# Hybrid attention and state-space layer with product-key experts

A Trainium2 kernel in raw Bass, and a series of changes to it. Each change is traced through the code, then its result is given.

The kernel takes three tiles of 128 tokens through projections, convolution, attention, a state-space mixer, two layer norms and a product-key expert layer. Sync streams weight halves through four buffers, TensorE fills four V banks and two S banks of PSUM, and VectorE and ScalarE drain them; counted semaphores such as `sb_filled` and `sb_drained` order each fill against the drains before it. The expert work of one tile is cut into ticks, which TensorE, ScalarE and VectorE run at named places, mostly inside the mixer of the next tile, up to `steps.limit`. GpSimd gathers the expert rows for the ticks once `idx_ready` allows. VectorE orders its own dependent instructions through `Own`, which counts `dve_step` and waits in `settle`.

## The inputs

The reference program's inputs, by name, type and shape:

~~~text
x_prompt: float32 [1, 256, 1024]
x_sample: float32 [8, 16, 1024]
cache_k: float32 [1, 8, 128, 4, 64]
cache_v: float32 [1, 8, 128, 4, 64]
cache_kidx: float32 [1, 8, 128, 64]
state_conv: float32 [1, 8, 3, 3072]
state_ssm: float32 [1, 8, 32, 64, 128]
w_in: float32 [1, 1024, 9060]
b_gate: float32 [1, 2048]
conv_w: float32 [1, 4, 3072]
conv_b: float32 [1, 3072]
dt_bias: float32 [1, 32]
a_log: float32 [1, 32]
d_skip: float32 [1, 32]
ssm_norm_w: float32 [1, 2048]
w_attn_br: float32 [1, 1024, 1024]
w_ssm_br: float32 [1, 2048, 1024]
w_out: float32 [1, 1024, 1024]
ln1_g: float32 [1, 1024]
ln1_b: float32 [1, 1024]
peer_wq: float32 [1, 1024, 2048]
peer_keys1: float32 [1, 128, 128]
peer_keys2: float32 [1, 128, 128]
peer_u: float32 [1, 16384, 1024]
peer_v: float32 [1, 16384, 1024]
ln2_g: float32 [1, 1024]
ln2_b: float32 [1, 1024]
~~~

## The kernel

This version passes the check below. Parts that the changes do not touch are left out, as marked.

~~~python
from contextlib import ExitStack, contextmanager
import numpy as np
import concourse.bass as bass
from concourse import mybir
from concourse.alu_op_type import AluOpType as ALU
ACT = mybir.ActivationFunctionType
F32 = mybir.dt.float32
U32 = mybir.dt.uint32
AX_X = mybir.AxisListType.X
ds = bass.ds
P = 128
D = 1024
KC = D // P
TILES = 3
TOK = TILES * P
SEQ, DEC_B, DEC_S, PAST = 256, 8, 16, 128
HEADS, HD, KVH, REP = 16, 64, 4, 4
IH = 4
CHUNK = 64
TOPK_P, TOPK_S = 64, 36
DI, SH, G, N = 2048, 32, 4, 128
CONV, CW = 3072, 4
CC = CONV // P
PH, NK, PTOP = 8, 128, 16
ALPHA = 2.0 ** 0.25
EPS = 1e-5
NEG = -1e30
GONE = -3e38
LOG_SCALE = HD ** -0.5
O_K, O_V, O_QI, O_KI, O_WI = 1024, 1280, 1536, 1792, 1856
O_Z = 1860
O_XBC = O_Z + DI
O_DT = O_XBC + CONV
O_GATE = O_DT + SH
SEG = DEC_S + CW - 1
ROWS = DEC_B * (CW - 1) + CW + 1
VR, SR = 4, 2
WB = 2
RING = 3
SLOTS = RING * WB
BLOCKS = PH * PTOP // WB
TOTAL = TILES * BLOCKS
TICKS = TOTAL + 2
PARTS = 4
PART = BLOCKS // PARTS
DIAGS = 4
EARLY, CONVS, HALF = 2, CC // 4, KC // 2
LATE = 8
STATES, SOON = 8, 6
FILLS = 8
FILL_AT = dict(dt=(2,), keys=(1,), item1=(1,), item2=(1, 0))
TICKS_AT = dict(dt=(0,), z=(1, 0), gates=(1, 0), xbt=(2,), y=(2, 1), late=(2, 1), last=(2,))
LN2_AT = {2 * BLOCKS + 12: 0, 2 * BLOCKS + 24: 1}
TILE = (2, 0, 1)
# ... lines 55 to 95 left out
class Steps:
    def __init__(self, tick, limit, places):
        self.tick, self.limit, self.places, self.n, self.seen = tick, limit, places, 0, []
    def run(self, times):
        for _ in range(times):
            if self.n < self.limit:
                self.tick(self.n)
                self.n += 1
    def at(self, place):
        share = self.places(place)
        self.run(share[self.seen.count(place) % len(share)])
        self.seen.append(place)
def tick_places(place):
    return TICKS_AT.get(place, (1,))
def fill_places(place):
    return FILL_AT.get(place, (0,))
class Count:
    def __init__(self, sem, start=0, step=1):
        self.sem, self.n, self.step = sem, start, step
    def give(self, ins):
        ins.then_inc(self.sem, self.step)
        self.n += 1
        return ins
    def take(self, eng):
        self.n += 1
        eng.wait_ge(self.sem, self.n * self.step)
    def upto(self, eng):
        eng.wait_ge(self.sem, self.n * self.step)
class Own:
    def __init__(self, eng, sem):
        self.eng, self.step = eng, Count(sem)
        self.last = self.step
    def __call__(self, ins, signal=None):
        self.last = self.step if signal is None else signal
        return self.last.give(ins)
    def settle(self):
        self.last.upto(self.eng)
class Pass:
    def __init__(self, n):
        self.n, self.t, self.streams, self.first = n, TILE[n], TILE[n] == 2, n == 0
        self.nrow = DEC_B * (CW - 1) if self.streams else CW - 1
        self.raw = DEC_B * SEG if self.streams else CW - 1 + P
        self.keys = 2 * P if self.t else P
def build(nc, a, out, where):
    ctx = ExitStack()
    with ctx:
        def sb(name, words, dt=F32):
            return ctx.enter_context(nc.sbuf_tensor(name, [P, words], dt))
        def sem(name):
            return ctx.enter_context(nc.semaphore(name))
        cst = sb("cst", a["table"].shape[1])
        def const(name):
            at, shape = where[name]
            v = cst[:, at:at + int(np.prod(shape))]
            if len(shape) == 2:
                v = v.rearrange("p (a b) -> p a b", a=shape[0])
            return v
# ... lines 153 to 161 left out
        LAY, CARRY, PEER = 18688, 3656, 2 * SLOTS * D
        KEPT = TILES * D + 2 * TILES * P + 256 + P + DIAGS * WB * 64 + 512
        BIG = sb("BIG", LAY + CARRY + PEER + KEPT)
        big = [0]
        def take(words):
            v = BIG[:, big[0]:big[0] + words]
            big[0] += words
            return v
        xT = take(KC * P).rearrange("p (k t) -> p k t", k=KC)
        C, YD, B, Z, GX, W = take(CC * P), take(3584), take(2048), take(2048), take(2048), take(4864)
# ... lines 172 to 178 left out
        H = [take(D) for _ in range(TILES)]
# ... lines 180 to 252 left out
        room = [None]
        def tiny(words, dt=F32):
            r = room[0]
            v = r[0][:, r[1]:r[1] + words]
            r[1] += words
            assert r[1] <= r[0].shape[1], r[1]
            return v if dt is F32 else v.bitcast(dt)
        room[0] = [YD[:, 2048:3584], 0]
        v16 = tiny(256).rearrange("p (c k) -> p c k", c=16)
        i16 = tiny(256, U32).rearrange("p (c k) -> p c k", c=16)
        f16 = tiny(256).rearrange("p (c k) -> p c k", c=16)
        ts16 = tiny(128).rearrange("p (h k) -> p h k", h=PH)
        pos, phi = tiny(128, U32), tiny(128, U32)
        phf, e1, e2 = tiny(128), tiny(128), tiny(128)
        room[0] = [small[:, :], 0]
        s8 = tiny(8)
        dtr, dtv, dta, dtu, dtw, av = (tiny(SH) for _ in range(6))
        acs, ex = tiny(2 * SH), tiny(3 * SH)
        negA = tiny(SH)
        dec = tiny(128).rearrange("p (c b) -> p c b", c=16)
        m8 = tiny(8)
        nmx, sums, rec = tiny(8), tiny(8), tiny(8)
        ms, rstd = tiny(8), tiny(8)
        norms = [(tiny(12), tiny(2), tiny(2)) for _ in range(2)]
        dots, gl, w8 = ([tiny(WB) for _ in range(2)] for _ in range(3))
        psum = [ctx.enter_context(nc.psum_tensor(f"bank{i}", [P, 512], F32)) for i in range(8)]
        acc = psum[6:8]
        const_in, rows_in, par_in, wdt_in, bg_in = (sem(s) for s in ("const_in", "rows_in", "par_in", "wdt_in", "bg_in"))
        w_in_sem = [sem(f"wbuf{i}_loaded") for i in range(4)]
        vb_filled, vb_drained = sem("v_bank_filled"), sem("v_bank_drained")
        sb_filled, sb_drained = sem("s_bank_filled"), sem("s_bank_drained")
        dve_step = sem("dve_step")
        fill_done, fill_kept = sem("sample_fill_done"), sem("sample_fill_kept")
        conv_done, silu_done, tails_ready = sem("conv_done"), sem("silu_done"), sem("tails_ready")
        rope_done, cache_in = sem("rope_done"), sem("cache_in")
        x_in, tails_out, kv_out, x2_in, ln1_in = ([sem(f"{s}{n}") for n in range(TILES)]
# ... lines 289 to 325 left out
        def _(sp):
            def load_x(q, dst, done):
                src = a["x_sample"].rearrange("b s n -> (b s) n") if q.streams else a["x_prompt"][0][q.t * P:(q.t + 1) * P]
                sp.dma_start(dst, src).then_inc(done, 16)
            def wtile(w, at, n=512):
                return w[:, at:at + n].rearrange("(k p) n -> p k n", p=P)
            w_in = a["w_in"][0]
            free = [None] * 4
            count, halves = [0], [0]
            def load(source, released):
                for h in range(2):
                    b = count[0] % 4
                    count[0] += 1
                    if free[b] is not None:
                        sp.wait_ge(*free[b])
                    sp.dma_start(wbuf[b], source[:, HALF * h:HALF * h + HALF, :]).then_inc(w_in_sem[b], 16)
                    if h == 1 and released is not None:
                        free[b] = released
                    else:
                        halves[0] += 1
                        free[b] = (half_used, halves[0])
            old = a["state_ssm"][0].rearrange("b (c h) q n -> c (h q) b n", h=2)
            new = out["s_ssm"][0].rearrange("b (c h) q n -> c (h q) b n", h=2)
            def old_state(c):
                sp.dma_start(passes[0].sst[c % STATES], old[c]).then_inc(old_in[c % STATES], 16)
# ... lines 351 to 367 left out
            for q in passes:
# ... lines 369 to 399 left out
                for i in range(2):
                    for b in range(2):
                        load(wtile(a["w_ssm_br"][0][D * b:D * (b + 1)], 512 * i),
                             (vb_filled, at["ym"][0] + i + 1) if b else None)
                    if i:
# ... lines 405 to 421 left out
                                     pso.rearrange("p (c n) -> p c n", c=16)).then_inc(pso_out, 16)
                    sp.wait_ge(y_done, n + 1)
                    for k, name in enumerate(("ln1_g", "ln1_b")):
                        sp.dma_start(ln1[:, k, :], a[name][0].partition_broadcast(P)).then_inc(ln1_in[n], 16)
                    sp.wait_ge(sb_filled, before[n, "ym"][1])
                    load_x(q, x2, x2_in[n])
                for b in range(2):
                    load(wtile(a["w_out"][0], 512 * b), (vb_filled, at["out"][0] + b + 1))
                if n + 1 < TILES:
                    sp.wait_ge(mixed_ready, 2 * (n + 1))
                    load_x(passes[n + 1], x1, x_in[n + 1])
                for j in range(4):
                    load(wtile(a["peer_wq"][0], 512 * j), (sb_filled, at["wq"][1] + (1, 3, 5, 6)[j]))
            sp.wait_ge(h_ready, TILES)
            for i, name in enumerate(("ln2_g", "ln2_b")):
                sp.dma_start(ln2[:, i, :], a[name][0].partition_broadcast(P)).then_inc(ln2_in, 16)
            for n, t in enumerate(TILE):
                dst = out["y_sample"].rearrange("b s n -> (b s) n") if t == 2 else out["y_prompt"][0][t * P:(t + 1) * P]
                sp.wait_ge(y_out_ready, n + 1)
                sp.dma_start(dst, yout[n]).then_inc(y_out, 16)
            sp.wait_ge(pso_out, 16)
            for q in passes:
                sp.wait_ge(kv_out[q.n], 16 * 3)
                if q.t:
                    sp.wait_ge(tails_out[q.n], 16)
            sp.wait_ge(y_out, 16 * TILES)
        @block.gpsimd
        def _(pool):
# ... lines 450 to 453 left out
            def gather(table, slot, col, done):
                pool.indirect_dma_start(slot, None, table, bass.IndirectOffsetOnAxis(ap=eidx[:, col:col + 1], axis=0)).then_inc(done, 16)
            for b in range(TICKS):
                if b < TOTAL:
                    if b % PART == 0:
                        pool.wait_ge(idx_ready, b // PART + 1)
                    for j in range(WB):
                        if b >= RING:
# ... lines 462 to 472 left out
        def _(pe):
# ... lines 474 to 478 left out
            def expert_rows(b, j):
                k = b % RING * WB + j
                pe.wait_ge(v_in[k], 16 * (b // RING + 1))
                dg = diag[:, b % DIAGS * WB + j, :]
                for i in range(2):
                    rows = slice(64 * i, 64 * i + 64)
                    for half in range(2):
                        last = mm(acc[i][64 * half:64 * half + 64, :], dg[rows, :],
                                  vslot[k][rows, 512 * half:512 * half + 512], start=False, stop=False, skip_group_check=True)
                last.then_inc(v_used, 1)
            def open_sums():
                for i in range(2):
                    mm(acc[i][:, :], zero, cst[:, 0:512], start=True, stop=False, skip_group_check=True)
            def close_sums():
                for i in range(2):
                    end = mm(acc[i][:, :], zero, cst[:, 0:512], start=False, stop=True, skip_group_check=True)
                end.then_inc(acc_full, 1)
            def tick(k):
                b = k - 2
                if b < 0:
                    return
                if b % BLOCKS == 0:
                    if b == 0:
                        pe.wait_ge(fill_kept, FILLS)
                    else:
                        pe.wait_ge(acc_read, b // BLOCKS)
                    open_sums()
                pe.wait_ge(diag_ready, b + 1)
                for j in range(WB):
                    expert_rows(b, j)
                if b % BLOCKS == BLOCKS - 1:
                    close_sums()
            steps = Steps(tick, 0, tick_places)
            def weights():
                b = tile_at[0] % 4
                tile_at[0] += 1
                loaded[b].take(pe)
                return wbuf[b]
            def row_tile(dst, lhs, first=True, end=True):
                for h in range(2):
                    w = weights()
                    for k in range(HALF):
                        last = mm(dst[:, :], lhs[:, HALF * h + k, :], w[:, k, :], start=(first and h + k == 0),
                                  stop=(end and h == 1 and k == HALF - 1))
                    if h == 0 or not end:
                        last.then_inc(half_used, 1)
                return last
            def in_tile(dst, j):
                if j >= 4:
                    mm(dst[:, :], ident[0:4, j - 4:j - 3].to_broadcast([4, P]), bgrow[0:4, :], start=True, stop=False)
                return row_tile(dst, xT, j < 4)
            def fill(k):
                if k >= FILLS:
                    return
                if k >= 2:
                    pe.wait_ge(fill_kept, k - 1)
                if k == 4:
                    pe.wait_ge(bg_in, 16)
                in_tile(psum[6 + k % 2], k).then_inc(fill_done, 1)
            fills = Steps(fill, FILLS + 1, fill_places)
            def vbank():
                vd.take(pe)
                return psum[vf.n % VR]
            def sbank():
                sd.take(pe)
                return psum[VR + sf.n % SR]
            def v_written():
                pe.wait_ge(vb_drained, VR + vf.n)
            def s_written():
                pe.wait_ge(sb_drained, SR + sf.n)
            def turn(dst, src, ids):
                return nc.tensor.transpose(dst, src, ids)
            def rows_to_T(src, quarter):
                dst = sbank()
                for i in range(4):
                    last = turn(dst[:, i * P:(i + 1) * P], src[:, (4 * quarter + i) * P:(4 * quarter + i + 1) * P], ident)
                sf.give(last)
            def x_to_T(q):
                pe.wait_ge(x_in[q.n], 16)
                if q.first:
                    pe.wait_ge(const_in, 16)
                for half in range(2):
                    rows_to_T(x1, half)
# ... lines 562 to 574 left out
            def mixer(q):
                t = q.t
                step = fills.at if q.first else steps.at
                def phase(name):
                    assert (vf.n, sf.n) == before[q.n, name], (name, vf.n, sf.n, before[q.n, name])
                def product(lhs, ring, bank):
                    ring.give(row_tile(bank(), lhs))
# ... lines 582 to 645 left out
                def turn_q(o):
                    dst = vbank()
                    for r in range(REP):
                        for half in range(2 if q.streams else 1):
                            last = mm(dst[64 * half:64 * half + 64, r * P:(r + 1) * P],
                                      qkv[:, o + r * HD:o + (r + 1) * HD], ident, start=True, stop=True)
                    vf.give(last)
# ... lines 653 to 816 left out
                for _ in range(2):
                    product(xT, vf, vbank)
                    step("out")
                phase("hT")
# ... lines 821 to 831 left out
                s_written()
                def scores(quarters, ring, bank):
                    s_written()
                    for quarter in quarters:
                        rows_to_T(qp, quarter)
                    s_written()
                    for quarter in quarters:
                        dst = bank()
                        for i in range(4):
                            last = mm(dst[:, i * P:(i + 1) * P], qT[:, 4 * quarter + i, :], keysT[:, i % 2, :],
                                      start=True, stop=True)
                        ring.give(last)
                phase("wq")
                for j in range(2):
                    product(xT, sf, sbank)
                    steps.at("wq")
                    scores((j,), vf, vbank)
                for j in range(2):
                    steps.at("late")
                    product(xT, sf, sbank)
                steps.at("late")
                steps.limit = q.n * BLOCKS + PART
                scores((2, 3), sf, sbank)
                phase("end")
                steps.at("late")
                if q.n + 1 < TILES:
                    x_to_T(passes[q.n + 1])
                for i in range(3):
                    if q.n + 1 < TILES and i < EARLY:
                        conv_tile(i)
                    steps.at("late")
            for q in passes:
                steps.limit = q.n * BLOCKS
                mixer(q)
            steps.limit = TICKS
            for _ in range(LATE):
                steps.at("last")
            places.append(steps.seen)
            steps.run(TICKS)
        @block.scalar
        def _(act):
            sf, sd = Count(sb_filled), Count(sb_drained, start=SR)
            act.sem_inc(sb_drained, SR)
            def bank():
                k = sf.n % SR
                sf.take(act)
                return psum[VR + k]
            def f(o, i, func=ACT.Copy, **kw):
                return nc.scalar.activation(o, i, func, **kw)
            def root(n, which, ready, done):
                mv, rs = norms[which][1:]
                act.wait_ge(ready, n + 1)
                f(rs[:, 0:1], mv[:, 1:2], ACT.Sqrt, bias=eps).then_inc(done, 1)
            def tick(k):
                if 1 <= k <= TOTAL:
                    act.wait_ge(w_ready, k)
                    if k > DIAGS:
                        act.wait_ge(v_used, WB * (k - DIAGS))
                    for j in range(WB):
                        last = f(diag[:, (k - 1) % DIAGS * WB + j, :], id64, scale=w8[(k - 1) % 2][:, j:j + 1])
                    last.then_inc(diag_ready, 1)
                if k < TOTAL:
                    act.wait_ge(dot_done, WB * (k + 1))
                    f(gl[k % 2], dots[k % 2], ACT.Gelu).then_inc(gelu_done, 1)
                if k in LN2_AT:
                    root(LN2_AT[k], 1, var2_ready, root2_ready)
            steps = Steps(tick, 0, tick_places)
            def kept(j):
                return (Z if j < 4 else GX)[:, j % 4 * 512:j % 4 * 512 + 512]
            def fill(k):
                k -= 1
                if 0 <= k < FILLS:
                    act.wait_ge(fill_done, k + 1)
                    f(kept(k), psum[6 + k % 2][:, :]).then_inc(fill_kept, 1)
            fills = Steps(fill, FILLS + 1, fill_places)
            def exp_scores(n, part):
                act.wait_ge(score_e, PARTS * n + part + 1)
                v = ts16[:, 2 * part:2 * part + 2, :]
                f(v, v, ACT.Exp).then_inc(score_v, 1)
            def keep_T(half):
                src = bank()
                sd.give(f(xT[:, 4 * half:4 * half + 4, :], src[:, :].rearrange("p (k s) -> p k s", k=4)))
            def conv_tile(q, i):
                src, c = bank(), slice(4 * i, 4 * i + 4)
                if q.streams:
                    for k in range(4):
                        last = f(q.xraw[:, 4 * i + k, :].rearrange("p (b s) -> p b s", b=DEC_B)[:, :, 3:SEG],
                                 src[:, k * P:(k + 1) * P].rearrange("p (b s) -> p b s", b=DEC_B))
                    sd.give(last)
                else:
                    sd.give(f(q.xraw[:, c, 3:3 + P], src[:, :].rearrange("p (c t) -> p c t", c=4)))
            def mixer(q):
                t = q.t
# ... lines 925 to 930 left out
                for i in range(EARLY, CONVS):
                    conv_tile(q, i)
                    if i == CONVS - 1 and not q.first:
                        exp_scores(q.n - 1, 2)
                    step("conv")
                src = bank()
                sd.give(f(dtr, src[:, 0:SH]))
                for j in range(4):
                    src = bank()
                    sd.give(f(qkv[:, j * 512:(j + 1) * 512], src[:, :]))
                    if j == 3 and not q.first:
                        exp_scores(q.n - 1, 3)
                    step("qkv")
                def time_steps():
                    act.wait_ge(dt_v, 2 * q.n + 1)
                    if q.first:
                        f(negA, headp[:, SH:2 * SH], ACT.Exp)
                    f(dtu, dta, ACT.Exp, scale=-1.0).then_inc(dt_e, 1)
                    act.wait_ge(dt_v, 2 * q.n + 2)
                    f(dtw, dtw, ACT.Ln).then_inc(dt_e, 1)
                    act.wait_ge(conv_done, CC * (q.n + 1))
                    f(C, C, ACT.Silu).then_inc(silu_done, 1)
                def glu():
                    f(Z, Z, ACT.Silu)
                    f(GX, GX, ACT.Sigmoid).then_inc(gates_ready, 1)
                if q.first:
                    time_steps()
                else:
                    for j in range(8):
                        src = bank()
                        sd.give(f(kept(j), src[:, :]))
                        if j == 5:
                            time_steps()
                        step("z" if j < 4 else "gates")
                    sd.upto(act)
                    glu()
                step("dt")
                if t != 0:
                    for c in range(6):
                        src = bank()
                        sd.give(f(tails[0:q.nrow, c * 512:(c + 1) * 512], src[0:q.nrow, :]))
                step("tails")
                src = bank()
                sd.give(f(q.kT[0:64, 0:4, q.own], src[0:64, :].rearrange("p (v s) -> p v s", v=4)))
                src = bank()
                sd.give(f(q.kT[0:64, 4, q.own], src[0:64, 0:P]))
                if q.streams:
                    for v in range(5):
                        src = bank()
                        sd.give(f(q.kcT[:, v, :, :], src[:, :].rearrange("p (j s) -> p j s", j=4)))
                step("keys")
                def exps(v):
                    n = q.n * KVH + v
                    act.wait_ge(max_ready, n + 1)
                    for r in range(REP):
                        o = 4 * (n % 2) + r
                        row = q.lm[n % 2][:, r, 0:q.keys]
                        last = f(row, row, ACT.Exp, scale=LOG_SCALE, bias=nmx[:, o:o + 1], accum_out=sums[:, o:o + 1])
                    last.then_inc(exp_done, 1)
                def keep_probs():
                    for half in range(2):
                        src = bank()
                        if half == 0 or t > 0:
                            sd.give(f(q.PT[:, half, :, :], src[:, :].rearrange("p (r s) -> p r s", r=REP)))
                        else:
                            sd.give(f(q.PT[:, 1, 0, :], src[:, 0:P]))
                def keep_heads(v):
                    if v == 0 and t != 0:
                        act.wait_ge(tails_out[q.n], 16)
                    src = bank()
                    sd.give(f(attnT[:, 2 * v:2 * v + 2, :], src[:, 0:256].rearrange("p (r s) -> p r s", r=2)))
                for m, v in enumerate(items):
                    last_kv = m > 1
# ... lines 1004 to 1019 left out
                for _ in range(2):
                    step("ya")
                act.wait_ge(sum_ready, q.n + 1)
                f(ex[:, 0:2 * SH], acs, ACT.Exp)
                f(ex[:, 2 * SH:3 * SH], ex[:, 2 * SH:3 * SH], ACT.Exp).then_inc(ex_ready, 1)
                act.wait_ge(vb_filled, before[q.n, "ssd"][0])
                for c in range(5):
                    src = bank()
                    sd.give(f(xbt[:, c * 512:(c + 1) * 512], src[:, :]))
                if t == 2:
                    src = bank()
                    sd.give(f(dec.rearrange("p c b -> p (c b)"), src[:, 0:P], ACT.Exp))
                step("xbt")
                for g in range(G):
                    act.wait_ge(seg_ready, q.n * G + g + 1)
                    f(q.MT[g % 2], q.MT[g % 2], ACT.Exp).then_inc(seg_exp, 1)
                    step("seg")
                    if t == 2:
                        for c in range(4):
                            for half in range(2):
                                src = bank()
                                sd.give(f(q.pT[:, 4 * half:4 * half + 4, c * P:(c + 1) * P],
                                          src[:, :].rearrange("p (b s) -> p b s", b=4)))
                    step("y")
                if t == 1:
                    for quarter in range(4):
                        src = bank()
                        sd.give(f(pso[:, quarter * 512:(quarter + 1) * 512], src[:, :]))
                act.wait_ge(ms_ready, q.n + 1)
                f(rstd[:, 0:G], ms[:, 0:G], ACT.Sqrt, scale=1.0 / 512, bias=eps).then_inc(rms_root, 1)
                for quarter in range(4):
                    src = bank()
                    for i in range(4):
                        c = 4 * quarter + i
                        last = f(yTv[:, c, :], src[:, i * P:(i + 1) * P], scale=normT[:, c:c + 1])
                    sd.give(last)
                step("yT")
                for _ in range(2):
                    step("ym")
                for half in range(2):
                    keep_T(half)
# ... lines 1061 to 1067 left out
                if q.first:
                    src = bank()
                    sd.give(f(keysT, src[:, 0:256].rearrange("p (a n) -> p a n", a=2)))
                def keep_qT(quarters):
                    for quarter in quarters:
                        src = bank()
                        sd.give(f(qT[:, 4 * quarter:4 * quarter + 4, :], src[:, :].rearrange("p (c s) -> p c s", c=4)))
                def keep_qp(j):
                    src = bank()
                    sd.give(f(qp[:, j * 512:(j + 1) * 512], src[:, :]))
                act.wait_ge(h_ready, q.n + 1)
                for j in range(2):
                    keep_qp(j)
                    steps.at("wq")
                    keep_qT((j,))
                for j in range(2, 4):
                    steps.at("late")
                    keep_qp(j)
                exp_scores(q.n, 0)
                steps.at("late")
                steps.limit = q.n * BLOCKS + PART
                keep_qT((2, 3))
                for quarter in (2, 3):
                    src = bank()
                    sd.give(f(sc[:, quarter * 512:(quarter + 1) * 512], src[:, :]))
                steps.at("late")
                if q.n + 1 < TILES:
                    for half in range(2):
                        keep_T(half)
                for i in range(3):
                    if q.n + 1 < TILES and i < EARLY:
                        conv_tile(passes[q.n + 1], i)
                    if i == 2:
                        exp_scores(q.n, 1)
                    steps.at("late")
            for q in passes:
                steps.limit = q.n * BLOCKS
                mixer(q)
            steps.limit = TICKS
            for i in range(LATE):
                if i in (LATE // 2 - 1, LATE - 1):
                    exp_scores(2, 2 + i // (LATE // 2))
                steps.at("last")
            places.append(list(steps.seen))
# ... lines 1112 to 1114 left out
        def _(dve):
            own = Own(dve, dve_step)
            vf, vd = Count(vb_filled), Count(vb_drained, start=VR)
            dve.sem_inc(vb_drained, VR)
            tt, tsc, stt = nc.vector.tensor_tensor, nc.vector.tensor_scalar, nc.vector.scalar_tensor_tensor
            cp = nc.vector.tensor_copy
            def bank():
                k = vf.n % VR
                vf.take(dve)
                return psum[k]
            def bc(ap, shape):
                return ap.to_broadcast([P] + list(shape))
            def layer_norm(v, o, n, which, g, b, ready, done, final):
                bns, mv, rs = norms[which]
                for half in range(2):
                    own(nc.vector.bn_stats(bns[:, 6 * half:6 * half + 6], v[:, half * 512:(half + 1) * 512]))
                own.settle()
                own(nc.vector.bn_aggr(mv, bns))
                own.settle()
                dve.sem_inc(ready, 1)
                dve.wait_ge(done, n + 1)
                own(nc.vector.reciprocal(rs[:, 1:2], rs[:, 0:1]))
                own.settle()
                own(tsc(v, v, mv[:, 0:1], rs[:, 1:2], ALU.subtract, ALU.mult))
                own.settle()
                own(tt(v, v, g, ALU.mult))
                own.settle()
                tt(o, v, b, ALU.add).then_inc(final, 1)
            def add_experts(n):
                dve.wait_ge(acc_full, n + 1)
                for half in range(2):
                    c = slice(half * 512, (half + 1) * 512)
                    for i in range(2):
                        rows = slice(64 * i, 64 * i + 64)
                        own(stt(H[n][rows, c], H[n][rows, c], ALPHA, acc[i][64 * half:64 * half + 64, :], ALU.mult, ALU.add))
                own.settle()
                dve.sem_inc(acc_read, 1)
            def last_norm(n):
                dve.wait_ge(ln2_in, 32)
                layer_norm(H[n], yout[n], n, 1, ln2[:, 0, :], ln2[:, 1, :], var2_ready, root2_ready, y_out_ready)
            def tick(k):
                b = k - 2
                if b and b % BLOCKS == 0:
                    add_experts(b // BLOCKS - 1)
                if 1 <= k <= TOTAL:
                    dve.wait_ge(gelu_done, k)
                    at = (k - 1) * WB
                    tt(w8[(k - 1) % 2], gl[(k - 1) % 2], gate[:, at:at + WB], ALU.mult).then_inc(w_ready, 1)
                if k < TOTAL:
                    for j in range(WB):
                        s = k % RING * WB + j
                        dve.wait_ge(u_in[s], 16 * (k // RING + 1))
                        nc.vector.tensor_tensor_reduce(uslot[s], uslot[s], H[k // BLOCKS], 1.0, 0.0, ALU.mult,
                                                       ALU.add, dots[k % 2][:, j:j + 1]).then_inc(dot_done, 1)
                if k in LN2_AT:
                    last_norm(LN2_AT[k])
            steps = Steps(tick, 0, tick_places)
            def fir(row, res, wr):
                own(tsc(res, row[0], wr[:, 24:25], wr[:, 28:29], ALU.mult, ALU.add))
                own.settle()
                for k in range(1, CW - 1):
                    own(stt(res, row[k], wr[:, 24 + k:25 + k], res, ALU.mult, ALU.add))
                    own.settle()
                return stt(res, row[3], wr[:, 27:28], res, ALU.mult, ALU.add)
            def mixer(q):
# ... lines 1180 to 1220 left out
                def rope(o, heads):
                    v = qkv[:, o:o + heads * HD].rearrange("p (h n) -> p h n", h=heads)
                    T = [x[:, 0:heads * 8].rearrange("p (h n) -> p h n", h=heads) for x in q.rtmp]
# ... lines 1224 to 1248 left out
                dve.wait_ge(dt_e, 2 * q.n + 1)
                tsc(dtw, dtu, 1.0, None, ALU.add).then_inc(dt_v, 1)
                own(tsc(dtv, dtu, 1.0, -1.0, ALU.add, ALU.add))
                dve.wait_ge(dt_e, 2 * q.n + 2)
# ... lines 1253 to 1275 left out
                def keep_q():
                    src = bank()
                    v = src[:, :].rearrange("p (r s) -> p r s", r=REP)
                    if t < 2:
                        vd.give(cp(q.qn[0:64, :, :], v[0:64]))
                    else:
                        cp(q.qn[0:64, :, :], v[0:64])
                        vd.give(tt(q.qm, v, bc(pair.unsqueeze(1), [REP, P]), ALU.mult))
                S = q.keys
# ... lines 1285 to 1319 left out
                def logits(v):
                    n = q.n * KVH + v
                    if v >= 2:
                        dve.wait_ge(sb_filled, first_s + 3 * (v - 2) + 2)
                    lm = q.lm[n % 2]
                    for pr in range(2):
# ... lines 1326 to 1331 left out
                    own.settle()
                    tsc(nmx[:, o:o + 4], nmx[:, o:o + 4], -LOG_SCALE, None, ALU.mult).then_inc(max_ready, 1)
                def normalise(v):
                    n = q.n * KVH + v
                    o = 4 * (n % 2)
                    dve.wait_ge(exp_done, n + 1)
                    own(nc.vector.reciprocal(rec[:, o:o + 4], sums[:, o:o + 4]))
                    own.settle()
                    lm = q.lm[n % 2]
                    tt(lm[:, :, 0:S], lm[:, :, 0:S], bc(rec[:, o:o + 4].unsqueeze(2), [REP, S]), ALU.mult).then_inc(probs_ready, 1)
# ... lines 1342 to 1365 left out
                own.settle()
                tt(ex[:, 2 * SH:3 * SH], acs[:, SH:2 * SH], acs[:, 0:SH], ALU.subtract).then_inc(sum_ready, 1)
                dve.wait_ge(ex_ready, q.n + 1)
                dve.wait_ge(kv_out[q.n], 16 * 3)
# ... lines 1370 to 1393 left out
                for g in range(G):
# ... lines 1395 to 1439 left out
                    own.settle()
                    own(nc.vector.tensor_tensor_reduce(q.ytmp, yg, yg, 1.0, 0.0, ALU.mult, ALU.add, ms[:, g:g + 1]))
                    step("y")
                own.settle()
# ... lines 1444 to 1451 left out
                for i in range(2):
                    src = bank()
                    c = slice(i * 512, i * 512 + 512)
                    g1 = GX[:, D + i * 512:D + i * 512 + 512]
                    own(tt(g1, src[:, :], g1, ALU.mult), vd)
                    own.settle()
                    tt(ya[:, c], ya[:, c], g1, ALU.add).then_inc(mixed_ready, 1)
                    step("ym")
                step("mixedT")
                dve.wait_ge(x2_in[q.n], 16)
                dve.wait_ge(ln1_in[q.n], 32)
                for b in range(2):
                    src = bank()
                    c = slice(b * 512, (b + 1) * 512)
                    own(stt(H[q.n][:, c], x2[:, c], ALPHA, src[:, :], ALU.mult, ALU.add), vd)
                    step("out")
                own.settle()
                layer_norm(H[q.n], H[q.n], q.n, 0, ln1[:, 0, :], ln1[:, 1, :], var1_ready, root1_ready, h_ready)
                step("hT")
                steps.at("wq")
                for part in range(2):
                    src = bank()
                    own(cp(sc[:, part * 512:(part + 1) * 512], src[:, :]), vd)
                    own.settle()
                    rest = iter(("wq",) * (part == 0) + ("late",) * 4)
                    pick(q.n, part, lambda: steps.at(next(rest)))
                    steps.limit = q.n * BLOCKS + PART
            def best_of_two(rows):
                for at in (slice(0, 8), slice(8, 16)):
                    for s, val, idx in rows:
                        own(nc.vector.max(val[:, at], s))
                    own.settle()
                    for s, val, idx in rows:
                        own(nc.vector.max_index(idx[:, at], val[:, at], s))
                    own.settle()
                    if at.start == 0:
                        for s, val, idx in rows:
                            own(nc.vector.match_replace(s, val[:, at], s, GONE))
                        own.settle()
            def pick(n, part, pause):
                chunks, heads = range(4 * part, 4 * part + 4), range(2 * part, 2 * part + 2)
                hs, ns = slice(2 * part, 2 * part + 2), slice(32 * part, 32 * part + 32)
                for c in chunks[::2]:
                    best_of_two([(sc[:, x * NK:(x + 1) * NK], v16[:, x, :], i16[:, x, :]) for x in (c, c + 1)])
                    pause()
                own(cp(f16[:, chunks[0]:chunks[-1] + 1, :], i16[:, chunks[0]:chunks[-1] + 1, :]))
                v4 = v16.rearrange("p (h a) k -> p h a k", a=2)
                for hh in heads:
                    own(tt(cand[:, hh % 2 * 256:(hh % 2 + 1) * 256].rearrange("p (i j) -> p i j", i=PTOP),
                           bc(v4[:, hh, 0, :].unsqueeze(2), [PTOP, PTOP]), bc(v4[:, hh, 1, :].unsqueeze(1), [PTOP, PTOP]),
                           ALU.add))
                own.settle()
                best_of_two([(cand[:, x % 2 * 256:(x % 2 + 1) * 256], ts16[:, x, :], pos[:, x * PTOP:(x + 1) * PTOP])
                             for x in heads])
                pause()
                f4 = f16.rearrange("p (h a) k -> p h a k", a=2)
                for a_half, (op, by, e) in enumerate(((ALU.logical_shift_right, 4, e1), (ALU.bitwise_and, 15, e2))):
                    own(tsc(phi[:, ns], pos[:, ns], by, None, op))
                    own.settle()
                    own(cp(phf[:, ns], phi[:, ns]))
                    own.settle()
                    own(tt(hot, bc(phf[:, ns].unsqueeze(2), [32, PTOP]), bc(iota.unsqueeze(1), [32, PTOP]), ALU.is_equal))
                    own.settle()
                    for hh in heads:
                        hv = hot[:, hh % 2 * PTOP:(hh % 2 + 1) * PTOP, :]
                        own(tt(hv, hv, bc(f4[:, hh, a_half, :].unsqueeze(1), [PTOP, PTOP]), ALU.mult))
                    own.settle()
                    own(nc.vector.tensor_reduce(e[:, ns], hot, AX_X, ALU.add))
                    own.settle()
                at = slice(n * P + 32 * part, n * P + 32 * part + 32)
                own(stt(eidx[:, at], e1[:, ns], float(NK), e2[:, ns], ALU.mult, ALU.add))
                own(cp(s8[:, hs], ts16[:, hs, 0]))
                own.settle()
                dve.sem_inc(idx_ready, 1)
                own(tt(ts16[:, hs, :], ts16[:, hs, :], bc(s8[:, hs].unsqueeze(2), [2, PTOP]), ALU.subtract))
                own.settle()
                dve.sem_inc(score_e, 1)
                pause()
                dve.wait_ge(score_v, PARTS * n + part + 1)
                own(nc.vector.tensor_reduce(s8[:, hs], ts16[:, hs, :], AX_X, ALU.add))
                own.settle()
                own(nc.vector.reciprocal(s8[:, hs], s8[:, hs]))
                own.settle()
                own(tt(gate[:, at].rearrange("p (h k) -> p h k", h=2), ts16[:, hs, :], bc(s8[:, hs].unsqueeze(2), [2, PTOP]),
                       ALU.mult))
                own.settle()
# ... lines 1538 to 1551 left out
_INS = ['x_prompt', 'x_sample', 'cache_k', 'cache_v', 'cache_kidx', 'state_conv', 'state_ssm', 'w_in', 'b_gate', 'conv_w',
        'conv_b', 'dt_bias', 'a_log', 'd_skip', 'ssm_norm_w', 'w_attn_br', 'w_ssm_br', 'w_out', 'ln1_g', 'ln1_b',
        'peer_wq', 'peer_keys1', 'peer_keys2', 'peer_u', 'peer_v', 'ln2_g', 'ln2_b']
_OUTS = [("y_prompt", (1, SEQ, D)), ("y_sample", (DEC_B, DEC_S, D)), ("p_k", (1, 1, SEQ, KVH, HD)), ("p_v", (1, 1, SEQ, KVH, HD)),
# ... lines 1556 to 1558 left out
def kernel(**inputs):
# ... lines 1560 to 1565 left out
    for name in _INS + ["table"]:
        v = np.ascontiguousarray(table if name == "table" else inputs[name])
        arrays[f"in_{name}_dram"] = v
        a[name] = nc.dram_tensor(f"in_{name}_dram", v.shape, _mybir.dt.from_np(v.dtype), kind="ExternalInput").ap()
    for name, shape in _OUTS:
        out[name] = nc.dram_tensor(f"out_{name}_dram", shape, F32, kind="ExternalOutput").ap()
# ... lines 1572 to 1575 left out
~~~

## The check

Each version is built for the chip and then run in the instruction-level simulator with its race detector on. The run must end, and the outputs must be finite and agree with the reference within bounds. A version can fail by a data race (a PSUM bank conflict among them), a semaphore race, a deadlock, NaN or inf, wrong values, a read of memory that it has not written, or a refusal by the build. The simulator fills memory that was never written with NaN and refuses most reads of bytes that still belong to an earlier tile.

## Change 1, to the kernel above

~~~diff
--- before.py
+++ after.py
@@ -1132,14 +1132,11 @@
                 own(nc.vector.bn_aggr(mv, bns))
                 own.settle()
                 dve.sem_inc(ready, 1)
+                own(stt(v, v, mv[:, 0:1], g, ALU.subtract, ALU.mult))
                 dve.wait_ge(done, n + 1)
                 own(nc.vector.reciprocal(rs[:, 1:2], rs[:, 0:1]))
                 own.settle()
-                own(tsc(v, v, mv[:, 0:1], rs[:, 1:2], ALU.subtract, ALU.mult))
-                own.settle()
-                own(tt(v, v, g, ALU.mult))
-                own.settle()
-                tt(o, v, b, ALU.add).then_inc(final, 1)
+                stt(o, v, rs[:, 1:2], b, ALU.mult, ALU.add).then_inc(final, 1)
             def add_experts(n):
                 dve.wait_ge(acc_full, n + 1)
                 for half in range(2):
~~~

In `layer_norm` the change applies the mean and `g` to `v` in one `stt` before the wait on `done`, and the reciprocal root and `b` in a second `stt` after it. Two things are to be checked: whether the `own.settle()` after the reciprocal also covers the first `stt`'s write of `v`, and whether the two `stt` calls together compute the same normalisation as the three instructions they replace.

`Own.__call__` gives each instruction without a `signal` one increment of `dve_step`, and `settle` waits for the full count. The new `stt` is one such instruction and the reciprocal is the next, with no `vd` signal between them to move `self.last`. The wait after the reciprocal needs both increments, so the final `stt` reads a finished `v` and a finished `rs[:, 1:2]`. The first `stt` reads `mv`, which the settle behind `bn_aggr` covers; `root` meanwhile only reads `mv[:, 1:2]` and writes `rs[:, 0:1]`.

In `add_experts`, `stt` combines its first input with the scalar and the result with the second input. So the first call leaves `(v - mean) * g`, and the second gives `(v - mean) * g * r + b`, with r the reciprocal root. The removed lines gave `((v - mean) * r) * g + b`. Since r is one value per partition, the two agree up to rounding. `g` and `b` are in SBUF by the waits on `ln1_in` and `ln2_in`, and `final` is still incremented once, by the instruction that writes `o`.

Verdict: it passes the check.

Result: the version passed the check.

## Change 2, to the kernel above

~~~diff
--- before.py
+++ after.py
@@ -431,7 +431,7 @@
                     sp.wait_ge(mixed_ready, 2 * (n + 1))
                     load_x(passes[n + 1], x1, x_in[n + 1])
                 for j in range(4):
-                    load(wtile(a["peer_wq"][0], 512 * j), (sb_filled, at["wq"][1] + (1, 3, 5, 6)[j]))
+                    load(wtile(a["peer_wq"][0], 512 * j), (sb_filled, at["wq"][1] + (1, 2, 5, 6)[j]))
             sp.wait_ge(h_ready, TILES)
             for i, name in enumerate(("ln2_g", "ln2_b")):
                 sp.dma_start(ln2[:, i, :], a[name][0].partition_broadcast(P)).then_inc(ln2_in, 16)
@@ -844,15 +844,16 @@
                 phase("wq")
                 for j in range(2):
                     product(xT, sf, sbank)
-                    steps.at("wq")
-                    scores((j,), vf, vbank)
+                    step("wq")
+                scores((0, 1), vf, vbank)
                 for j in range(2):
                     steps.at("late")
                     product(xT, sf, sbank)
                 steps.at("late")
-                steps.limit = q.n * BLOCKS + PART
                 scores((2, 3), sf, sbank)
                 phase("end")
+                steps.at("late")
+                steps.limit = q.n * BLOCKS + PART
                 steps.at("late")
                 if q.n + 1 < TILES:
                     x_to_T(passes[q.n + 1])
@@ -962,7 +963,6 @@
                         if j == 5:
                             time_steps()
                         step("z" if j < 4 else "gates")
-                    sd.upto(act)
                     glu()
                 step("dt")
                 if t != 0:
@@ -1078,18 +1078,19 @@
                 act.wait_ge(h_ready, q.n + 1)
                 for j in range(2):
                     keep_qp(j)
-                    steps.at("wq")
-                    keep_qT((j,))
+                    step("wq")
+                keep_qT((0, 1))
                 for j in range(2, 4):
                     steps.at("late")
                     keep_qp(j)
-                exp_scores(q.n, 0)
                 steps.at("late")
-                steps.limit = q.n * BLOCKS + PART
                 keep_qT((2, 3))
                 for quarter in (2, 3):
                     src = bank()
                     sd.give(f(sc[:, quarter * 512:(quarter + 1) * 512], src[:, :]))
+                exp_scores(q.n, 0)
+                steps.at("late")
+                steps.limit = q.n * BLOCKS + PART
                 steps.at("late")
                 if q.n + 1 < TILES:
                     for half in range(2):
@@ -1468,14 +1469,15 @@
                 own.settle()
                 layer_norm(H[q.n], H[q.n], q.n, 0, ln1[:, 0, :], ln1[:, 1, :], var1_ready, root1_ready, h_ready)
                 step("hT")
-                steps.at("wq")
-                for part in range(2):
+                for _ in range(2):
+                    step("wq")
+                for quarter in range(2):
                     src = bank()
-                    own(cp(sc[:, part * 512:(part + 1) * 512], src[:, :]), vd)
-                    own.settle()
-                    rest = iter(("wq",) * (part == 0) + ("late",) * 4)
-                    pick(q.n, part, lambda: steps.at(next(rest)))
-                    steps.limit = q.n * BLOCKS + PART
+                    own(cp(sc[:, quarter * 512:(quarter + 1) * 512], src[:, :]), vd)
+                own.settle()
+                pick(q.n, 0, lambda: steps.at("late"))
+                steps.limit = q.n * BLOCKS + PART
+                pick(q.n, 1, lambda: steps.at("late"))
             def best_of_two(rows):
                 for at in (slice(0, 8), slice(8, 16)):
                     for s, val, idx in rows:
~~~

The change groups the first two `peer_wq` products before their scores, moves `steps.limit` and `exp_scores(q.n, 0)` later, and drops `sd.upto(act)` before `glu()`. Two things are to be checked: whether the `sb_filled` counts and `late` places agree across the engines in the new order, and whether the `kept(j)` copies into `Z` and `GX` are complete before `glu()` reads them.

Counted from `at["wq"][1]`, TensorE's S fills become products at 1 and 2, turns of `qp` at 3 and 4, products at 5 and 6, then two turns and two score banks. ScalarE drains in that order, and `(1, 2, 5, 6)` names the four products. TensorE, ScalarE and VectorE each visit eight `late` places and raise `steps.limit` after the fourth. This place holds.

In pass 1 the copies `sd.give(f(kept(j), src[:, :]))` fill `Z` for j 0 to 3 and `GX` for j 4 to 7. With two S banks, `sd.take(pe)` admits fill j once drain j - 2 is counted, so ScalarE's wait for fill 7 covers copies 0 to 5. `f(Z, Z, ACT.Silu)` is therefore ordered. The tick after j = 6 waits for `w_ready`, `dot_done` and `v_used`, and what these wait for on ScalarE, such as the `gelu_done` of the tick before it, lies ahead of copy 6.

No wait covers copies 6 and 7, the upper half of `GX`, yet `f(GX, GX, ACT.Sigmoid)` reads all of it. The Trainium skill's VectorE page reports stale same-engine reads without a semaphore, on ScalarE too. The read races with copy 6.

Verdict: it fails with a data race.

Result: the version failed with a data race.

~~~text
RaceCondition: Single-core race (core 0)
READ(BIG) without proper synchronization with prior op WRITE(BIG) which is Activation instruction #239, but this READ is only synchronized with Activation instructions through #237.
Prior Instruction I-9427 : ACT Activation wait:S[s_bank_filled]>=115 out=[dt.float32@BIG_set+12800:[[39880, 128], [1, 512]]] in=[dt.float32@bank4_set:[[512, 128], [1, 512]], 0, 1, 0] func=ActivationFunctionType.Copy  update:S[s_bank_drained]++1
Current Instruction I-9437 : ACT Activation out=[dt.float32@BIG_set+11776:[[39880, 128], [1, 2048]]] in=[dt.float32@BIG_set+11776:[[39880, 128], [1, 2048]], 0, 1, 0] func=ActivationFunctionType.Sigmoid  update:S[gates_ready]++1
~~~

## Change 3, on top of change 1

This one passes the check and is taken as given; later changes start from it.

~~~diff
--- before.py
+++ after.py
@@ -273,6 +273,7 @@
         m8 = tiny(8)
         nmx, sums, rec = tiny(8), tiny(8), tiny(8)
         ms, rstd = tiny(8), tiny(8)
+        warm = tiny(1)
         norms = [(tiny(12), tiny(2), tiny(2)) for _ in range(2)]
         dots, gl, w8 = ([tiny(WB) for _ in range(2)] for _ in range(3))
         psum = [ctx.enter_context(nc.psum_tensor(f"bank{i}", [P, 512], F32)) for i in range(8)]
@@ -905,6 +906,7 @@
                     f(kept(k), psum[6 + k % 2][:, :]).then_inc(fill_kept, 1)
             fills = Steps(fill, FILLS + 1, fill_places)
             def exp_scores(n, part):
+                f(warm, eps, ACT.Exp)
                 act.wait_ge(score_e, PARTS * n + part + 1)
                 v = ts16[:, 2 * part:2 * part + 2, :]
                 f(v, v, ACT.Exp).then_inc(score_v, 1)
@@ -981,6 +983,7 @@
                 step("keys")
                 def exps(v):
                     n = q.n * KVH + v
+                    f(warm, eps, ACT.Exp)
                     act.wait_ge(max_ready, n + 1)
                     for r in range(REP):
                         o = 4 * (n % 2) + r
@@ -1045,6 +1048,7 @@
                     for quarter in range(4):
                         src = bank()
                         sd.give(f(pso[:, quarter * 512:(quarter + 1) * 512], src[:, :]))
+                f(warm, eps, ACT.Sqrt)
                 act.wait_ge(ms_ready, q.n + 1)
                 f(rstd[:, 0:G], ms[:, 0:G], ACT.Sqrt, scale=1.0 / 512, bias=eps).then_inc(rms_root, 1)
                 for quarter in range(4):
~~~

## Change 4, on top of change 3

~~~diff
--- before.py
+++ after.py
@@ -881,6 +881,7 @@
                 return nc.scalar.activation(o, i, func, **kw)
             def root(n, which, ready, done):
                 mv, rs = norms[which][1:]
+                f(warm, eps, ACT.Sqrt)
                 act.wait_ge(ready, n + 1)
                 f(rs[:, 0:1], mv[:, 1:2], ACT.Sqrt, bias=eps).then_inc(done, 1)
             def tick(k):
@@ -906,7 +907,6 @@
                     f(kept(k), psum[6 + k % 2][:, :]).then_inc(fill_kept, 1)
             fills = Steps(fill, FILLS + 1, fill_places)
             def exp_scores(n, part):
-                f(warm, eps, ACT.Exp)
                 act.wait_ge(score_e, PARTS * n + part + 1)
                 v = ts16[:, 2 * part:2 * part + 2, :]
                 f(v, v, ACT.Exp).then_inc(score_v, 1)
~~~

The change removes the `warm` activation with `ACT.Exp` from `exp_scores` and adds one with `ACT.Sqrt` to `root`, ahead of its wait on `ready`. Two things are to be checked: whether `eps` is loaded and `warm` free of readers wherever `root` runs, and whether `exp_scores` still orders its read and write of `ts16` by `score_e` and `score_v` alone.

The version it starts from already reads `eps` in `exps` of the first pass, ahead of any `root`, and no printed line writes it. `warm` has no reader, so only its writers matter: `exps`, the `ms_ready` root and now `root`. Between the `ms_ready` write and the first norm's `root` lie four `yT` drains and two `keep_T` drains; with two S banks, a wait for one fill implies the drain two back, so the earlier write is covered. After that `root`, `act.wait_ge(h_ready, q.n + 1)` follows VectorE's wait on `done`, which stands behind the new write. Ticks 140 and 152 of `LN2_AT` are twelve apart. Tick 141 waits for `w_ready` 141, sent after VectorE's `last_norm(0)` waited on `root2_ready`, so the write in tick 140 is covered as well.

In `pick`, VectorE settles its subtraction from `ts16` before `dve.sem_inc(score_e, 1)`, and reads `ts16` again only after `score_v`. `exp_scores` waits for `PARTS * n + part + 1` on the one and increments the other from the activation itself. The removed line touched neither semaphore nor `ts16`.

Verdict: it passes the check.

Result: the version passed the check.
